# A change to a kernel

A Trainium2 kernel in raw Bass. Each change is traced through the code before it is run; then its result is given, and at the end why.

## The inputs

From the reference program:

~~~python
D_MODEL = 1024
BATCH = 1
SEQ = 256
DEPTH = 2
MEM_LEN = 256
EPS = 1e-6
GLA_HEADS = 4
GLA_DV = 96
GLA_DK = 48
GLA_QK = GLA_HEADS * GLA_DK
GLA_WIDTH = GLA_HEADS * GLA_DV
GLA_GATE_RANK = 16
GLA_TAU = 16.0
GLA_CHUNK = 64
CONV_WIDTH = 256
CONV_K = 3
MLA_HEADS = 6
MLA_NOPE = 64
MLA_ROPE = 32
MLA_V = 64
MLA_Q_RANK = 256
MLA_KV_RANK = 256
MLA_WIDTH = MLA_HEADS * MLA_V
ROPE_BASE = 10000.0
Q_BLOCK = 128
D_MIX = GLA_WIDTH + CONV_WIDTH + MLA_WIDTH
MEM_HEADS = 4
MEM_HEAD_DIM = 128
MEM_INNER = MEM_HEADS * MEM_HEAD_DIM
IN_SPLITS = (GLA_QK, GLA_QK, GLA_WIDTH, GLA_GATE_RANK, GLA_WIDTH,
             CONV_WIDTH, CONV_WIDTH, CONV_WIDTH, CONV_WIDTH,
             MLA_Q_RANK, MLA_KV_RANK, MLA_ROPE, MLA_WIDTH)
IN_WIDTH = sum(IN_SPLITS)
N_A_LAYERS = DEPTH // 2
N_B_LAYERS = DEPTH - N_A_LAYERS
D_FF = 2816
RMS_EPS = 1e-6
S5_GROUP_CH = 16
S5_GROUPS = D_MODEL // S5_GROUP_CH
S5_STATE = 64
DT_MIN = 0.001
DT_MAX = 0.1
N_HEADS = 16
HEAD_DIM = D_MODEL // N_HEADS
def setup_inputs(seed=0):
    out = dict(first_inputs(seed))
    for name, value in second_inputs(seed + 1).items():
        if name != "x":
            out[name + "_2"] = value
    return out
def setup_inputs(seed=0):
    import zlib
    import numpy as np
    out = dict(_drawn_inputs(seed))
    spreads = {}
    factors = {'gla_b_gate': 8.0,
     'gla_norm': 4.701,
     'mla_q_norm': 8.0,
     'mla_kv_norm': 8.0,
     'norm_xattn': 8.0,
     'norm_mem': 8.0,
     'ffn1_norm_2': 4.89,
     'mix_norm_2': 6.037,
     'ffn2_norm_2': 5.372,
     's5_a_re_2': 64.0,
     's5_a_im_2': 2.713,
     's5_log_dt_2': 2.806,
     's5_b_re_2': 3.773,
     's5_b_im_2': 3.841,
     's5_c_re_2': 3.835,
     's5_c_im_2': 3.807,
     'kv_norm_2': 8.0,
     'k_norm_cmp_2': 31.417,
     'k_norm_slc_2': 8.0,
     'k_norm_win_2': 8.0,
     'cmp_pos_k_2': 8.0,
     'q_norm_2': 8.0,
     'cmp_pos_v_2': 8.0}
    for name, (base, spread) in spreads.items():
        noise = np.random.default_rng([zlib.crc32(name.encode()), seed]).standard_normal(out[name].shape)
        drawn = base * np.exp(spread * noise) if base else spread * noise
        out[name] = __import__('jax').numpy.asarray(drawn.astype(out[name].dtype))
    for name, factor in factors.items():
        out[name] = (out[name] * factor).astype(out[name].dtype)
    return out
~~~

## The kernel

This version passes the check below. Parts that the changes do not touch are left out, as marked.

~~~python
import math
from contextlib import ExitStack
import numpy as np
import concourse.bass as bass
from concourse import mybir
F32 = mybir.dt.float32
F32R = mybir.dt.float32r
I32 = mybir.dt.int32
U8 = mybir.dt.uint8
ALU = mybir.AluOpType
ACT = mybir.ActivationFunctionType
AX = mybir.AxisListType
P = 128
SEQ, D, DEPTH = 256, 1024, 2
T = SEQ // P
KT = D // P
# ... lines 17 to 37 left out
FC = 256
NFC = D_FF // FC
GROUPS, STATE, GCH = 64, 64, 16
NJ = GROUPS // 2
NH, HD, NKV = 16, 64, 4
# ... lines 43 to 46 left out
ARENA = 25792
# ... lines 48 to 52 left out
RING = 6
# ... lines 54 to 65 left out
def bc(ap, axis, n):
    a = [list(x) for x in ap.ap]
    a.insert(axis, [0, n])
    return bass.AP(tensor=ap.tensor, offset=ap.offset, ap=a)
class Book:
# ... lines 71 to 76 left out
    def done(self, sem, *labels, frees=()):
        n = self.count[sem] = self.count.get(sem, 0) + 1
        for x in labels:
            assert x not in self.seen, x
            self.seen[x] = (sem, n)
        for bank in frees:
            self.new_frees.setdefault(bank, []).append((sem, n))
        return self.sems[sem], 1
    def when(self, label):
        if not self.final:
            return self.sems["weights_used"], 1
        sem, n = self.values[label]
        return self.sems[sem], n
# ... lines 90 to 94 left out
def build(nc, book, d, out, bias_rows):
    ctx = ExitStack()
    done, when = book.done, book.when
    with ctx:
# ... lines 99 to 108 left out
        f_silu = sb("f_silu", [P, T, FC])
        f_hid = sb("f_hid", [P, T, FC])
        gain = sb("gain", [P, P])
        ident = sb("ident", [P, P])
# ... lines 113 to 118 left out
        arena = sb("arena", [P, ARENA])
        psum = ctx.enter_context(nc.psum_tensor("psum", [P, 8, 512], F32))
# ... lines 121 to 198 left out
        def two_heads(v):
            return v.rearrange("p (a k) -> p a k", a=2)
# ... lines 201 to 209 left out
        for e in ("pe", "act", "dve", "pool"):
            for s in ("setup", "lift", "norm", "acc", "gla", "conv", "mla", "softmax", "mem", "s5", "nsa", "cmp"):
                sem(f"{s}_{e}")
# ... lines 213 to 229 left out
        def split(name, w, width=512):
# ... lines 231 to 264 left out
        def hi_parts(act, end):
            for u in range(conv_next["act"], min(end, N_UNITS)):
                s = u % RING
                act.wait_ge(w_landed[s], 32 * (u // RING + 1))
                if u >= RING:
                    act.wait_ge(used, u - RING + 1)
                nc.scalar.activation(w_hi[:, s, 0:size(u)], w_raw[:, s, 0:size(u)], ACT.Copy).then_inc(hi_ready, 1)
            conv_next["act"] = max(end, conv_next["act"])
        def lo_parts(dve, end):
            for u in range(conv_next["dve"], min(end, N_UNITS)):
                s = u % RING
                dve.wait_ge(hi_ready, u + 1)
                nc.vector.tensor_tensor(w_lo[:, s, 0:size(u)], w_raw[:, s, 0:size(u)],
                                        w_hi[:, s, 0:size(u)].bitcast(F32), ALU.subtract).then_inc(lo_ready, 1)
            conv_next["dve"] = max(end, conv_next["dve"])
# ... lines 280 to 282 left out
        def take(pe, pool, name):
            b = pools[pool][turn[pool] % len(pools[pool])]
            turn[pool] += 1
            free_bank(pe, b, name)
            return b
        def free_bank(pe, b, name):
            if b in holder and book.final:
                assert holder[b] in book.frees, holder[b]
                for s, n in book.frees[holder[b]]:
                    pe.wait_ge(sems[s], n)
            holder[b] = name
# ... lines 294 to 299 stand in the diff
            k, kts = x_first, sum(units[u][1] for u in range(first, first + n_units))
            for u in range(first, first + n_units):
                s = u % RING
# ... lines 303 to 327 left out
        def chunk_end(name):
            return chunks[name][0] + chunks[name][1]
        def pe_lift(pe, tag, src, n, ready, pairs=None, pool=None):
            for f in range(n // 2) if pairs is None else pairs:
# ... lines 332 to 338 left out
                last.then_inc(*done("lift_pe", f"{tag}.turned{f}"))
        def act_lift(act, tag, n, g, first=0, pairs=None):
            for f in range(n // 2) if pairs is None else pairs:
                act.wait_ge(*when(f"{tag}.turned{f}"))
# ... lines 343 to 366 left out
        def act_squares(act, tag, src, i, width, ready, junk_free):
            for x in ([] if callable(ready) else list(ready)) + list(junk_free):
                act.wait_ge(*when(x))
            for t in range(T):
                if callable(ready):
                    act.wait_ge(*when(ready(t)))
# ... lines 373 to 376 left out
        def dve_mean(dve, tag, i, n, width, ready):
            dve.wait_ge(*when(ready))
# ... lines 379 to 394 left out
        def act_root_table(act, tag, after):
            for x in after:
                act.wait_ge(*when(x))
            nc.scalar.activation(ssq[:, 119:120], ident[:, 0:1], ACT.Sqrt).then_inc(*done("norm_act", f"{tag}.table"))
        def act_norm(act, tag, i, ready, junk_free=()):
# ... lines 400 to 404 left out
        def dve_residual(dve, tag, names, before={}):
# ... lines 406 to 427 left out
        def pe_turn(pe, tag, j, job):
# ... lines 429 to 435 left out
            last.then_inc(*done("softmax_pe", f"{tag}.turned{j}"))
        def act_exp(act, tag, j, job):
            for i in range(2):
                act.wait_ge(*when(f"{tag}.max{j}"))
                if j >= len(job["slots"]):
                    act.wait_ge(*when(f"{tag}.turned{j - len(job['slots'])}"))
                nk = job["nk"]
                src = slot(j, job, 0)[:, i, 0:nk] if job["bias"] is not None else bank(f"{tag}.s{j}")[:, i * SEQ:i * SEQ + nk]
# ... lines 444 to 483 left out
        def pool_attend(pool, tag, jobs):
            for j, job in enumerate(jobs):
                pool.wait_ge(*when(f"{tag}.g{j}"))
                p = slot(j, job, 1)[:, :, 0:job["nk"]]
                nc.gpsimd.tensor_tensor(p, p, bc(soft[:, j % len(job["slots"]), 1, 1, :], 2, job["nk"]), ALU.mult
                                        ).then_inc(*done("softmax_pool", f"{tag}.p{j}.1"))
        def act_turned(act, tag, j, job):
            act.wait_ge(*when(f"{tag}.turned{j}"))
            if j >= len(job["slots"]):
                act.wait_ge(*when(f"{tag}.pv{j - len(job['slots'])}"))
# ... lines 494 to 503 stand in the diff
                if j in between:
                    between[j]()
                pe_turn(pe, tag, j, jobs[j])
                if j >= 1:
                    pe.wait_ge(*when(f"{tag}.pt_sb{j - 1}"))
                    pv(pe, j - 1).then_inc(*done("softmax_pe", f"{tag}.pv{j - 1}"))
            pe.wait_ge(*when(f"{tag}.pt_sb{n - 1}"))
            pv(pe, n - 1).then_inc(*done("softmax_pe", f"{tag}.pv{n - 1}"))
        def act_attend(act, tag, jobs, between={}):
            n = len(jobs)
            m = AHEAD
            for j in range(m):
                act_exp(act, tag, j, jobs[j])
            for j in range(n):
                if j + m < n:
                    act_exp(act, tag, j + m, jobs[j + m])
                if j in between:
                    between[j]()
                act_turned(act, tag, j, jobs[j])
        def dve_attend(dve, tag, jobs, between={}):
            n = len(jobs)
            m = AHEAD
            for j in range(m):
                dve_max(dve, tag, j, jobs[j])
            for j in range(n):
                if j in between:
                    between[j]()
                dve_scale(dve, tag, j, jobs[j])
                if j + m < n:
                    dve_max(dve, tag, j + m, jobs[j + m])
        def mla_jobs(l):
            jobs = []
# ... lines 536 to 546 left out
        def mem_jobs(l):
            jobs = []
# ... lines 549 to 566 left out
        def small_loads(eng, first):
            n = [0]
            def gain_row(r, src, c=0):
                if src.shape[-1] >= P:
                    src = src.rearrange("l (k p) -> (l k) p" if len(src.shape) == 2 else "(k p) -> k p", p=P)
                else:
                    src = src.rearrange("(k p) -> k p", k=1)
# ... lines 574 to 588 left out
            for r, name in enumerate(("q_norm", "k_norm_cmp", "k_norm_slc", "k_norm_win")):
                src = d[name][0] if name == "q_norm" else d[name]
# ... lines 591 to 612 left out
        def pool_setup(pool):
            def step(ins, label):
                ins.then_inc(*done("setup_pool", label))
                pool.wait_ge(*when(label))
# ... lines 617 to 644 left out
        def pool_zero(pool, l):
            if l:
                pool.wait_ge(*when(f"mla{l - 1}.sm.pv5"))
            for b, x in ((la, "la"), (qd, "qd"), (ki, "ki"), (ke, "ke"), (am, "am"), (qdz[0], "q0"), (qdz[1], "q1")):
                if l and x == "q0":
                    pool.wait_ge(*when(f"mem{l - 1}.sm.pv3"))
                nc.gpsimd.memset(b, 0.0).then_inc(*done("setup_pool", f"zero_{x}{l}"))
        def pe_setup(pe):
            pe.wait_ge(loads["gains_first"], GAIN_LOADS_FIRST * 16)
            pe.wait_ge(*when("ident"))
# ... lines 655 to 675 left out
        def dve_rope_tables(dve):
            def step(ins, label):
                ins.then_inc(*done("setup_dve", label))
                dve.wait_ge(*when(label))
# ... lines 680 to 685 left out
            step(nc.vector.tensor_tensor(ang, freq, bc(pos_f, 2, 16), ALU.mult), "rope_ang")
            step(nc.vector.tensor_scalar(k, ang, 1 / (2 * math.pi), MAGIC, ALU.mult, ALU.add), "rope_k0")
            step(nc.vector.tensor_scalar(k, k, MAGIC, None, ALU.subtract), "rope_k")
            step(nc.vector.scalar_tensor_tensor(r, k, -c1, ang, ALU.mult, ALU.add), "rope_r1")
            step(nc.vector.scalar_tensor_tensor(r, k, -c2, r, ALU.mult, ALU.add), "rope_r2")
            step(nc.vector.scalar_tensor_tensor(r, k, -c3, r, ALU.mult, ALU.add), "rope_r3")
# ... lines 692 to 694 left out
            step(nc.vector.scalar_tensor_tensor(r, rope_cs[:, 1], math.pi / 2, k, ALU.add, ALU.add), "rope_c0")
# ... lines 696 to 699 left out
        def pe_mem_lift(pe, l, pairs):
            pe.wait_ge(loads["x"], 16 * (l + 1))
            pe_lift(pe, f"memx{l}", nat(mix), KT, lambda f: ["ident"], pairs=pairs)
# ... lines 703 to 706 left out
        def pe_mem_kv(pe, l):
            if l == 0:
                pe_mem_lift(pe, l, range(KT // 2))
# ... lines 710 to 720 stand in the diff
                                                   src(t, 2 * a + i), ident[:])
                last.then_inc(*done("lift_pe", f"{tag}.headed{a}"))
        def heads_out(eng, who, tag, dst, n, width, label, scale=None, pairs=None):
            for a in range(n // 2) if pairs is None else pairs:
                eng.wait_ge(*when(f"{tag}.headed{a}"))
                o, i = dst[0:width, 2 * a:2 * a + 2, :], bank(f"{tag}.hb{a}")[0:width, :].rearrange("p (a k) -> p a k", a=2)
# ... lines 727 to 730 left out
                ins.then_inc(*done(f"lift_{who}", f"{label}{a}", frees=(f"{tag}.hb{a}",)))
# ... lines 732 to 877 left out
        def pe_gla_d(pe, l):
            for nm, src in (("q", qd), ("k", ki)):
# ... lines 880 to 885 left out
                last.then_inc(*done("gla_pe", f"gla{l}.{nm}turned"))
# ... lines 887 to 914 left out
        def dve_gla_e(dve, l, between={}):
# ... lines 916 to 968 left out
        def pool_gla_out(pool, l):
# ... lines 970 to 975 left out
            nc.gpsimd.tensor_tensor(g8, g8, bc(gnorm, 1, 8), ALU.mult).then_inc(*done("gla_pool", f"gla{l}.o_gain1"))
# ... lines 977 to 1054 left out
        def dve_mla_up(dve, l):
# ... lines 1056 to 1058 left out
            def rotate(tag, x1, x2, shape, o1, o2, ready):
# ... lines 1060 to 1073 left out
                nc.vector.tensor_tensor(o1, f[0], f[1], ALU.subtract).then_inc(*done("mla_dve", f"{tag}.o0"))
                nc.vector.tensor_tensor(o2, f[2], f[3], ALU.add).then_inc(*done("mla_dve", f"{tag}.o1"))
# ... lines 1076 to 1085 left out
        def pe_mla(pe, l, between):
            jobs = mla_jobs(l)
            def pv(pe, j):
# ... lines 1089 to 1102 left out
        def dve_mla_gate(dve, l, t):
            dve.wait_ge(*when(f"mla{l}.sm.r{3 * t + 2}"))
            g = cols("mgate", t).rearrange("p (a k) -> p a k", a=MLA_H)
            nc.vector.tensor_tensor(g, g, bc(mla_r[:, t], 2, MLA_V), ALU.mult).then_inc(*done("mla_dve", f"mla{l}.gate{t}"))
        def dve_mla_out(dve, l):
            a = GLA_W + CW
            dve_mla_gate(dve, l, 1)
            for t in range(T):
                dve.wait_ge(*when(f"mla{l}.gate{t}"))
                dve.wait_ge(*when(f"mla{l}.sm.pv{3 * t + 2}"))
# ... lines 1113 to 1204 left out
        def pe_mem(pe, l):
            jobs = mem_jobs(l)
# ... lines 1207 to 1210 left out
            def pv(pe, j):
# ... lines 1212 to 1229 left out
        def act_mem(act, l):
# ... lines 1231 to 1245 left out
            act_attend(act, f"mem{l}.sm", mem_jobs(l),
                       between={1: lambda: hi_parts(act, chunk_end(name) + 1), 2: lambda: hi_parts(act, chunk_end(name) + 2)})
            for t in range(T):
                act.wait_ge(*when(f"mem{l}.sm.pv{2 * t + 1}"))
# ... lines 1250 to 1259 left out
        def dve_mem(dve, l):
# ... lines 1261 to 1269 left out
            dve_attend(dve, f"mem{l}.sm", mem_jobs(l),
                       between={j: lambda n=n: lo_parts(dve, chunk_end(f"wq{l}.0") + n) for j, n in ((2, 1), (3, 2))})
# ... lines 1272 to 1307 left out
        def sp_ffn(sp, f):
            w_in, w_out = ffn_rows(f)
            u0 = ffn_first[f]
            def step_in(u, s0, c):
                for k in range(4):
# ... lines 1313 to 1315 left out
                    for i in range(2):
                        src = w_in[(2 * k + i) * P:(2 * k + i + 1) * P, :].rearrange("p (x n) -> p x n", x=2)
                        sp.dma_start(w_raw[:, s, i * 512:(i + 1) * 512].rearrange("p (x n) -> p x n", x=2),
                                     src[:, :, bass.ds(c * FC, FC)]).then_inc(w_landed[s], 16)
# ... lines 1320 to 1338 left out
        def pe_ffn(pe, f, lifted=0, hooks={}, next_lift=None):
# ... lines 1340 to 1358 left out
            def out_unit(u, s, k, first):
                pe.wait_ge(lo_ready, u + 1)
                for t in range(T):
                    xh, xl = f_hi[:, k, t * P:(t + 1) * P], f_lo[:, k, t * P:(t + 1) * P]
                    whi, wlo = w_hi[:, s, :], w_lo[:, s, :]
                    for x, w in ((xh, whi), (xh, wlo), (xl, whi)):
                        for n in range(2):
                            last = nc.tensor.matmul(psum[:, FF_ACC[2 * t + n], :], x, w[:, n * 512:(n + 1) * 512],
                                                    start=(first and w is whi and x is xh), stop=False,
                                                    skip_group_check=True)
# ... lines 1369 to 1503 left out
        def dve_ffn(dve, f, first=None, early=None, lifted=0, hooks={}, next_lift=None, next_weights=True, in_tail=None):
# ... lines 1505 to 1511 left out
            def hidden(c):
# ... lines 1513 to 1517 left out
                for t in range(T):
                    b = FF_FIRST[t] if isinstance(c, int) and c == 0 else t
                    nc.vector.scalar_tensor_tensor(f_hid[:, t, :], psum[:, b, FC:2 * FC], rstd[:, i + t:i + t + 1],
                                                   f_silu[:, t, :], ALU.mult, ALU.mult).then_inc(hid_done, 1)
            def hidden_lo(c, hi=f_hi, lo=f_lo):
                dve.wait_ge(fhi_done, c + 11 * f)
                nc.vector.tensor_tensor(lo[:, :, :], psum[:, 6, :].rearrange("p (a k) -> p a k", a=2),
                                        hi[:, :, :].bitcast(F32), ALU.subtract).then_inc(flo_done, 1)
# ... lines 1526 to 1586 left out
        NC4 = SEQ // L4
        HJ = NJ // 2
        s5_E = area("s5_E", NJ, 2, P, at=common)
        s5_D = area("s5_D", NJ, 2, P)
        s5_T = area("s5_T", NJ, L4, 2 * GCH)
        s5_cos = area("s5_cos", NJ // 4, 4 * NC4)
        s5_sT = area("s5_sT", 6, NJ)
        s5_sin = area("s5_sin", NJ // 4, 4 * NC4, at=areas["sm_p"][0])
        E0, D0, T0 = areas["s5_E"][0], areas["s5_D"][0], areas["s5_T"][0]
        half_e = NJ * P
        s5_par = area("s5_par", 16, P, at=E0 + half_e + 1024)
# ... lines 1598 to 1609 left out
        t_iota = area("t_iota", NC4, at=sum(areas["s5_cos"]) - NC4)
        pads = ((area("pad0r", HJ, L4, 2 * GCH, at=E0 + half_e), area("pad0i", HJ, L4, 2 * GCH)),
                (area("pad1r", HJ, L4, 2 * GCH, at=areas["s5_cos"][0]), area("pad1i", HJ, L4, 2 * GCH, at=T0 + 2048)))
        g_rows = [arena[:, areas[x][0]:areas[x][0] + 512] for x in ("pad0r", "pad1r")]
        half_pi, one = gain[:, 124:125], gain[:, 125:126]
        coef = area("coef", 2, 4 * NC4, at=0)
        s5_rows = area("s5_rows", SEQ)
        s5_diag = area("s5_diag", T, P)
        s5_row_both = area("s5_row_both", SEQ + NC4, at=areas["s5_rows"][0])
        s5_row_by_s = s5_row_both[:, SEQ:SEQ + NC4]
        u_by_s = w_raw[:, 2:4, :].rearrange("p a (s x) -> p a s x", s=L4)
        u_by_j = w_raw[:, 4:6, :].rearrange("p a (j x) -> p a j x", j=4)
# ... lines 1622 to 1629 stand in the diff
        sg = sm_p.rearrange("p a b c -> p a (b c)")
        for a in range(2):
            load_sem(f"s5u{a}")
            load_sem(f"s5v{a}")
        def pool_s5_loads(pool):
            pool.wait_ge(*when("mla1.mix1"))
            pool.wait_ge(*when("gla1.mix"))
            for i, nm in enumerate(("s5_a_re", "s5_a_im")):
# ... lines 1638 to 1640 left out
        def pool_s5(pool):
            pool.wait_ge(*when("final.h11"))
            for i, nm in enumerate(("s5_b_re", "s5_b_im")):
# ... lines 1644 to 1646 left out
            for i, nm in enumerate(("s5_c_re", "s5_c_im")):
                pool.dma_start(c_nat[:, i], d[nm][0].rearrange("g h p -> (g h) p").rearrange("(t r) p -> r t p", r=P)
                               ).then_inc(loads["s5b"], 16)
            def step(ins, label):
                ins.then_inc(*done("s5_pool", label))
                pool.wait_ge(*when(label))
# ... lines 1653 to 1666 left out
            def rotate(tag, out_re, out_im, x_re, x_im, y_re, y_im, shape, sign):
                t0, t1 = [s5_tmp[:, i].rearrange("p (j h) -> p j h", h=shape) for i in range(2)]
                for i, (o, a, b, f) in enumerate(((out_re, x_re, x_im, ALU.subtract if sign > 0 else ALU.add),
                                                  (out_im, x_im, x_re, ALU.add if sign > 0 else ALU.subtract))):
                    nc.gpsimd.tensor_tensor(t0, a, y_re, ALU.mult).then_inc(*done("s5_pool", f"{tag}.a{i}"))
# ... lines 1672 to 1676 left out
            for h2 in range(2):
# ... lines 1678 to 1682 left out
                for i in range(2):
                    nc.gpsimd.memset(pads[h2][i], 0.0).then_inc(*done("s5_pool", f"s5.pad0{h2}{i}"))
# ... lines 1685 to 1703 left out
            pool.dma_start(bias_rows[:, 0:SHIFTED], bc(bias_r[0:NH, 0:SKEW + 1], 1, SHIFTED)).then_inc(loads["bias_out"], 16)
# ... lines 1705 to 1707 left out
            for r in range(L4):
                for h2 in range(2):
                    js = slice(HJ * h2, HJ * h2 + HJ)
                    ar, ai = bc(s5_sT[:, 4, js], 2, 2 * GCH), bc(s5_sT[:, 5, js], 2, 2 * GCH)
                    o = [s5_D[:, js, i, 2 * GCH * r:2 * GCH * (r + 1)] for i in range(2)]
                    x = [s5_D[:, js, i, 2 * GCH * (r - 1):2 * GCH * r] if r else c_base[i][:, js] for i in range(2)]
                    rotate(f"s5.D{r}{h2}", o[0], o[1], x[0], x[1], ar, ai, 2 * GCH, -1)
                if r == 1:
                    pool.wait_ge(*when("s5.Gt1"))
                    step(nc.gpsimd.iota(t_iota, pattern=[[1, NC4]], base=0, channel_multiplier=0,
                                        allow_small_or_imprecise_dtypes=True), "s5.iota")
# ... lines 1719 to 1725 stand in the diff
            move_u(pool, 1, U_MOVES[11:16], "s5v")
            pool.wait_ge(*when("s5.rows"))
            for a in range(2):
                pool.wait_ge(loads[f"s5u{a}"], U_DONE[a][0])
                pool.wait_ge(loads[f"s5v{a}"], U_DONE[a][1])
# ... lines 1731 to 1748 stand in the diff
                pool_y_lo(pool, k)
        def pool_y_lo(pool, k):
            pool.wait_ge(*when(f"s5.hi{k}"))
            nc.gpsimd.tensor_tensor(x_lo[:, k, :], y_gelu[k], x_hi[:, k, :].bitcast(F32), ALU.subtract
                                    ).then_inc(*done("s5_pool", f"s5.lo{k}"))
# ... lines 1754 to 1765 left out
        def act_s5_params_3(act):
            act.wait_ge(*when("s5.turned"))
# ... lines 1768 to 1771 left out
        def pool_s5_params(pool, part):
            def step(ins, label):
                ins.then_inc(*done("s5_pool", label))
                pool.wait_ge(*when(label))
# ... lines 1776 to 1811 left out
        def pe_s5_params(pe):
# ... lines 1813 to 1817 left out
            nc.tensor.transpose(psum[0:NH, b, 256:256 + NBUCKET], rel_nat[0:NBUCKET, :], ident[0:NBUCKET, 0:NBUCKET]
                                ).then_inc(*done("s5_pe", "s5.turned"))
# ... lines 1820 to 1857 left out
        def s5_angles(eng, ops, sem, n):
# ... lines 1859 to 1867 left out
            ops.tensor_scalar(k, t, MAGIC, MAGIC, ALU.add, ALU.subtract).then_inc(*done(sem, f"s5.round{n}"))
            eng.wait_ge(*when(f"s5.round{n}"))
            ops.tensor_tensor(t, t, k, ALU.subtract).then_inc(*done(sem, f"s5.frac{n}"))
# ... lines 1871 to 1909 left out
        def pe_s5(pe):
# ... lines 1911 to 1922 left out
            def drive(q):
                pe.wait_ge(*when(f"s5.us{q}"))
                b = take(pe, "S", f"s5.bu{q}")
                for i in range(2):
                    for j in range(4):
                        last = nc.tensor.matmul(psum[:, b, i * 256 + j * NC4:i * 256 + (j + 1) * NC4], s5_E[:, 4 * q + j, i, :], u4[q][j],
                                                start=True, stop=True)
                last.then_inc(*done("s5_pe", f"s5.bu{q}"))
            def y_turn(q):
                pe.wait_ge(*when(f"s5.yc{q}"))
                b = take(pe, "A", f"s5.ytb{q}")
                for r in range(L4):
                    for x in range(2):
                        half = slice(NC4 * x, NC4 * x + NC4)
                        last = nc.tensor.matmul(psum[half, b, r * NC4:(r + 1) * NC4], y_chunk[q][half, r * NC4:(r + 1) * NC4],
                                                ident[half, half], start=True, stop=True)
# ... lines 1939 to 1941 left out
            for q in range(KT):
                b = take(pe, "A", f"s5.yb{q}")
                y = [psum[NC4 * x:NC4 * x + NC4, b, 0:256].rearrange("p (r a k) -> p r a k", r=L4, a=2) for x in range(2)]
                for j in BY_HALF:
                    last = nc.tensor.matmul(y[j // 2][:, :, j % 2, :], u4[q][j], s5_T[:, 4 * q + j].rearrange("p r h -> p (r h)"),
                                            start=(j % 2 == 0), stop=False, skip_group_check=True)
# ... lines 1948 to 1958 stand in the diff
                if q % 2 and q >= 3:
                    pe_y_nat(pe, q // 2 - 1)
            y_turn(KT - 1)
            pe_chunk(pe, "glu.0", lifted="s5", after={7: lambda: pe_y_nat(pe, 3)})
            pe_chunk(pe, "glu.1", after={6: lambda: pe_ffn_lift(pe, 1, [0]), 8: lambda: pe_ffn_lift(pe, 1, [1])})
        def pe_y_nat(pe, f):
            pe.wait_ge(*when(f"s5.gelu{2 * f + 1}"))
            b = take(pe, "T", f"s5.ynb{f}")
            for t in range(T):
                for c in range(2):
                    last = nc.tensor.transpose(psum[:, b, (2 * t + c) * P:(2 * t + c + 1) * P],
                                               y_gelu[2 * f + c][:, t * P:(t + 1) * P], ident[:])
# ... lines 1971 to 2030 left out
        def dve_turned(dve, f):
            dve.wait_ge(lo_ready, ffn_first[0] + 66)
            dve.wait_ge(*when(f"s5x.turned{f}"))
# ... lines 2034 to 2039 left out
        def dve_s5(dve):
# ... lines 2041 to 2044 left out
            for t in range(T):
                nc.vector.tensor_scalar(s5_diag[:, t], ident[:], rstd[:, 60 + t:61 + t], None, ALU.mult).then_inc(*done("s5_dve", f"s5.diag{t}"))
            dve.wait_ge(*when("s5.row"))
            nc.vector.tensor_copy(s5_row_both, bank("s5.rowb")[:, 0:SEQ + NC4]).then_inc(*done("s5_dve", "s5.rows", frees=("s5.rowb",)))
            dve.wait_ge(*when("s5.rows"))
            def scale_u4(q):
# ... lines 2051 to 2053 left out
                u = u_by_j[:, q // 4, :, (q % 4) * NC4:(q % 4 + 1) * NC4]
                nc.vector.tensor_tensor(u, u, bc(s5_row_by_s, 1, 4), ALU.mult).then_inc(*done("s5_dve", f"s5.us{q}"))
            for q in range(4):
                scale_u4(q)
            def products(q):
                dve.wait_ge(*when(f"s5.bu{q}"))
# ... lines 2060 to 2066 stand in the diff
                                            ).then_inc(*done("s5_dve", f"s5.m{q}.{i}", frees=((f"s5.bu{q}",) if i else ())))
            products(0)
            for q in range(KT):
                m = turned[q % 2]
                dve.wait_ge(*when(f"s5.m{q}.1"))
                nc.vector.tensor_tensor(m[:, 0, 0], m[:, 0, 0], m[:, 1, 1], ALU.add).then_inc(*done("s5_dve", f"s5.w{q}.0"))
                nc.vector.tensor_tensor(m[:, 0, 1], m[:, 0, 1], m[:, 1, 0], ALU.subtract).then_inc(*done("s5_dve", f"s5.w{q}.1"))
                dve.wait_ge(*when(f"s5.coef{q + 1}"))
                for i in range(2):
                    dve.wait_ge(*when(f"s5.w{q}.1"))
                    nc.vector.tensor_tensor_scan(m[:, 1, i], coef[:, q % 2], m[:, 0, i], 0.0, ALU.mult, ALU.add
# ... lines 2078 to 2088 left out
            for c in range(2):
# ... lines 2090 to 2093 left out
                for t in range(T):
# ... lines 2095 to 2103 left out
                    nc.vector.tensor_tensor(hv, hv, x, ALU.add).then_inc(*done("s5_dve", f"s5.h{c}{t}"))
        def dve_y(dve, k):
# ... lines 2106 to 2108 left out
            nc.vector.scalar_tensor_tensor(uT[k], uT[k], gcol["d_skip"][:, k:k + 1], y, ALU.mult, ALU.add
# ... lines 2110 to 2119 left out
        def sp_s5(sp):
            sp.wait_ge(lo_ready, ffn_first[0] + 66)
            for a in range(2):
# ... lines 2123 to 2129 stand in the diff
        top[0] = common
        kTz = area("kTz", 8, 2, SEQ)
        vn = area("vn", T, 2, NKV * HD)
# ... lines 2133 to 2161 left out
        def pool_kv(pool):
            def step(ins, label):
                ins.then_inc(*done("nsa_pool", label))
                pool.wait_ge(*when(label))
# ... lines 2166 to 2215 left out
        def pe_kv_hidden(pe):
# ... lines 2217 to 2220 left out
            for x in range(2):
                pe.wait_ge(*when(f"cmp.src{x}1"))
# ... lines 2223 to 2249 left out
        def pe_kv_last(pe):
# ... lines 2251 to 2253 left out
            nc.tensor.transpose(psum[:, b, 0:NKV * NCMP], kc_nat[0:NKV * NCMP].rearrange("p a d -> p (a d)"),
                                ident[0:NKV * NCMP, 0:NKV * NCMP]).then_inc(*done("cmp_pe", "cmp.kt"))
        def act_kv(act):
# ... lines 2257 to 2263 left out
            for t in range(T):
                nc.scalar.activation(sn[:, t].rearrange("p g (a x) -> p g a x", a=2),
                                     bc(bank(f"kv.0.t{t}").rearrange("p (g x) -> p g x", x=HD), 2, 2), ACT.Copy, scale=r(t)
                                     ).then_inc(*done("acc_act", f"kv.0.src{t}", frees=(f"kv.0.t{t}",)))
# ... lines 2268 to 2278 left out
            for f in range(2):
                for s in range(2):
# ... lines 2281 to 2283 left out
                    nc.scalar.activation(src2[HD:P, s, 2 * f:2 * f + 2, 0:SEQ - 1], b[HD:P, :, 1:SEQ], ACT.Copy
                                         ).then_inc(*done("cmp_act", f"cmp.src{s}{f}", frees=(f"cmp.sb{s}{f}",)))
# ... lines 2286 to 2294 left out
        def act_kv_hidden(act):
            act.wait_ge(*when("cmp.hid"))
            hb = bank("cmp.hb")
            nc.scalar.activation(posb, hb[:, 60:60 + P + 1:P], ACT.Copy).then_inc(*done("cmp_act", "cmp.posb"))
# ... lines 2299 to 2302 left out
            nc.scalar.activation(hid_v[:, :, :, 0:NCMP], bc(hb[:, P:P + 60].rearrange("p (g c) -> p g c", g=NKV), 2, QPK),
                                 ACT.Gelu_apprx_tanh, bias=posb[:, 1:2]).then_inc(*done("cmp_act", "cmp.hid_v", frees=("cmp.hb",)))
# ... lines 2305 to 2341 left out
        def dve_kv_first(dve):
# ... lines 2343 to 2345 left out
            nc.vector.tensor_reduce(ssq[:, RI_K:RI_K + 16], ksq, AX.X, ALU.add).then_inc(*done("nsa_dve", "nsa.kss"))
# ... lines 2347 to 2353 left out
        def dve_kv_rest(dve):
            dve_mean(dve, "cmp.k", RI_KC, 1, HD, "cmp.sq")
            dve.wait_ge(*when("nsa.hm"))
            for x in range(2):
                src = bank("cmp.ob")[:, P + x * HD:P + (x + 1) * HD]
                nc.vector.tensor_tensor(vcz[:, 8 * x:8 * x + 8, :], bc(src, 1, 8), bc(head_mask, 2, HD), ALU.mult
# ... lines 2360 to 2363 left out
        def nsa_jobs():
            assert SEQ // 64 <= 8 and SEQ <= 512
            jobs = []
            for t in range(T):
                for a in range(NH // 2):
                    for br in range(2):
                        nk = P * (t + 1)
                        jobs.append(dict(
                            nk=nk, scale=HD ** -0.5, gate=gate[:, t, 2 * a:2 * a + 2, br + 1],
                            q=[qT[HD * i:HD * i + HD, a, t * P:(t + 1) * P] for i in range(2)],
                            k=[kTz[HD * i:HD * i + HD, NKV * br + a // 2, i, 0:nk] for i in range(2)], by_rows=True,
                            late=None, bias=BT[:, 2 * a:2 * a + 2, SEQ - nk:SEQ], slots=slots_nsa, ready=[], a=a, t=t, br=br))
            return jobs
# ... lines 2377 to 2379 left out
            sp_units(sp, ffn_first[2] + 66, ffn_first[3])
        def pe_nsa(pe):
            pe_chunk(pe, "qg.0", lifted="qx", after={2: lambda: pe_lift(pe, "qx", nat(h), KT, h_ready("ff2"), pairs=[2, 3])})
# ... lines 2383 to 2393 stand in the diff
                                            kcTz[:, :, NCMP * (a // 2):NCMP * (a // 2) + n_blocks(t)], start=True, stop=True)
                last.then_inc(*done("cmp_pe", f"cmp.s{t}"))
            o_banks = [[take(pe, "A", f"nsa.o{t}{x}") for x in range(2)] for t in range(T)]
            jobs = nsa_jobs()
            def pv(pe, j):
                job = jobs[j]
                a, t, nb = job["a"], job["t"], job["nk"] // P
                for i in range(2):
                    for kb in range(nb):
                        last = nc.tensor.matmul(
                            psum[HD * i:HD * i + HD, o_banks[t][a // 4], (a % 4) * P:(a % 4 + 1) * P],
                            vn[:, kb, job["br"], HD * (a // 2):HD * (a // 2) + HD], slot(j, job, 2)[:, i * nb + kb, :],
                            start=False, stop=True, skip_group_check=True)
                return last
            def compressed_turn():
                for t in range(T):
                    pe.wait_ge(*when(f"cmp.p{t}"))
                    b = take(pe, "T", f"cmp.ptb{t}")
                    for x in range(2):
                        last = nc.tensor.transpose(psum[:, b, x * P:(x + 1) * P],
                                                   xc[:, t, 8 * x:8 * x + 8, :].rearrange("p h c -> p (h c)"), ident[:])
                    last.then_inc(*done("cmp_pe", f"cmp.pt{t}"))
            def compressed_out():
                pe.wait_ge(*when("cmp.pT1"))
                pe.wait_ge(*when("cmp.vc1"))
                for t in range(T):
                    for a in range(NH // 2):
# ... lines 2421 to 2427 stand in the diff
        def act_nsa(act):
            act_lift(act, "qx", KT, gcol["mix_norm1"])
            hi_parts(act, chunk_start("qg.0") + RING)
            act_norm(act, "qn", RI_QN, ["ff2.h11"], ["kvn.sq1"])
            act.wait_ge(*when("qn.rstd"))
            for c, (first, n) in enumerate(Q_HEADS):
                if c < 2:
                    hi_parts(act, chunk_end(f"qg.{c}") + RING - 1)
                act.wait_ge(used, chunk_end(f"qg.{c}"))
                for t in range(T):
                    r = rstd[:, RI_QN + t:RI_QN + t + 1]
                    b = bank(f"qg.{c}.t{t}")
                    nc.scalar.activation(q_nat2[:, t, HD * first:HD * (first + n)], b[:, 0:HD * n], ACT.Copy, scale=r
                                         ).then_inc(*done("nsa_act", f"nsa.q{c}{t}", frees=((f"qg.{c}.t{t}",) if c < 2 else ())))
                if c < 2:
                    act_root(act, f"nsa.q{c}", q_rows(c)[0], q_rows(c)[1])
# ... lines 2444 to 2455 stand in the diff
                nc.scalar.activation(x, x, ACT.Exp).then_inc(*done("cmp_act", f"cmp.e{t}"))
            def compressed_turned():
                for t in range(T):
# ... lines 2459 to 2465 stand in the diff
                    nc.scalar.activation(x_hi[:, 4 * x:4 * x + 4, t * P:(t + 1) * P],
                                         bank(f"nsa.o{t}{x}").rearrange("p (a k) -> p a k", a=4), ACT.Copy
                                         ).then_inc(*done("nsa_act", f"nsa.hi{t}{x}"))
# ... lines 2469 to 2471 left out
        def dve_nsa(dve):
            dve_lift(dve, "qx", KT, gcol["mix_norm1"], pairs=[1, 2, 3])
            lo_parts(dve, chunk_start("qg.0") + RING)
            dve_norm(dve, "qn", RI_QN)
            lo_parts(dve, chunk_end("qg.0") + RING - 1)
# ... lines 2477 to 2479 left out
            for c, (first, n) in enumerate(Q_HEADS):
# ... lines 2481 to 2485 left out
                nc.vector.tensor_reduce(ssq[:, i:i + rows], squares[c], AX.X, ALU.add).then_inc(*done("nsa_dve", f"nsa.qss{c}"))
# ... lines 2487 to 2489 left out
                rq = rstd[:, i:i + rows].rearrange("p (t a) -> p t a", t=T)
                for x in ((0, 4), (4, 8)) if c == 0 else ((0, n),):
# ... lines 2492 to 2498 stand in the diff
            for t in range(T):
                n = n_blocks(t)
# ... lines 2501 to 2503 left out
                nc.vector.scalar_tensor_tensor(x, bank(f"cmp.scores{t}")[:, 0:256].rearrange("p (a c) -> p a c", a=NH)[:, :, 0:n],
                                               HD ** -0.5, BT[:, :, first:first + CMP_STRIDE * (n - 1) + 1:CMP_STRIDE],
                                               ALU.mult, ALU.add).then_inc(*done("cmp_dve", f"cmp.x{t}", frees=(f"cmp.scores{t}",)))
                dve.wait_ge(*when(f"cmp.x{t}"))
# ... lines 2508 to 2513 stand in the diff
                    m, r = cm[:, 2 * t], cm[:, 2 * t + 1]
                    def step(ins, label):
                        ins.then_inc(*done("cmp_dve", label))
                        dve.wait_ge(*when(label))
                    dve.wait_ge(*when(f"cmp.e{t}"))
                    step(nc.vector.tensor_reduce(m, x, AX.X, ALU.add), f"cmp.sum{t}")
                    step(nc.vector.reciprocal(r, m), f"cmp.r{t}")
                    dve.wait_ge(*when("nsa.gate1"))
                    step(nc.vector.tensor_tensor(m, r, gate[:, t, :, 0], ALU.mult), f"cmp.g{t}")
# ... lines 2523 to 2529 stand in the diff
                    nc.vector.tensor_tensor(x_lo[:, 4 * x:4 * x + 4, t * P:(t + 1) * P],
                                            bank(f"nsa.o{t}{x}").rearrange("p (a k) -> p a k", a=4),
                                            x_hi[:, 4 * x:4 * x + 4, t * P:(t + 1) * P].bitcast(F32), ALU.subtract
# ... lines 2533 to 2539 left out
        def sp_units(sp, first, last):
            for u in range(first, last):
                src, per, n = units[u]
# ... lines 2543 to 2546 left out
                for i in range(2):
                    half = slice(i * per // 2, (i + 1) * per // 2)
                    sp.dma_start(w_raw[:, s, 0:per * n].rearrange("p (c n) -> p c n", c=per)[:, half], src[:, half]
                                 ).then_inc(w_landed[s], 16)
        @block.sync
        def _(sp):
# ... lines 2553 to 2577 left out
        def _(pool):
# ... lines 2579 to 2591 left out
        def _(pe):
# ... lines 2593 to 2608 left out
        def _(act):
# ... lines 2610 to 2627 left out
        def _(dve):
# ... lines 2629 to 2648 left out
    for _ in range(2):
# ... lines 2650 to 2661 left out
~~~

## The check

Each version is built for the chip and then run in the instruction-level simulator with its race detector on. The run must end, and the outputs must be finite and agree with the reference within bounds. A version can fail by a data race, a semaphore race, a deadlock, NaN or inf, wrong values, a read of memory that it has not written, or a refusal by the build. The simulator fills memory that was never written with NaN and refuses most reads of bytes that still belong to an earlier tile.

## Change 1, to the kernel above

~~~diff
--- before.py
+++ after.py
@@ -294,6 +294,9 @@
             book.new_banks[name] = b
         def bank(name):
             return psum[:, book.banks.get(name, 0), :]
+        def pe_busy(pe, b, n):
+            for _ in range(n):
+                nc.tensor.matmul(two_heads(psum[:, b, 0:2 * P]), ident[:], bc(ident[:], 1, 2), start=True, stop=True)
         def pe_chunk(pe, name, x_first=0, lifted=None, after={}, tiles_last=False, tiles_first=None):
             first, n_units, n = chunks[name]
             banks = [take(pe, "A", f"{name}.t{t}") for t in range(T)]
@@ -494,10 +497,12 @@
             n = 2 * job["nk"] // P
             nc.scalar.activation(slot(j, job, 2)[:, 0:n, :], bank(f"{tag}.pt{j}")[:, 0:n * P].rearrange("p (a k) -> p a k", a=n),
                                  ACT.Copy).then_inc(*done("softmax_act", f"{tag}.pt_sb{j}", frees=(f"{tag}.pt{j}",)))
-        def pe_attend(pe, tag, jobs, pv, between={}):
+        def pe_attend(pe, tag, jobs, pv, between={}, waiting={}):
             n, m = len(jobs), AHEAD + 1
             for j in range(m):
                 pe_scores(pe, tag, j, jobs[j])
+                if j in waiting:
+                    waiting[j]()
             for j in range(n):
                 if j + m < n:
                     pe_scores(pe, tag, j + m, jobs[j + m])
@@ -710,11 +715,15 @@
             pe_chunk(pe, f"memk{l}", lifted=f"memx{l}")
             pe_chunk(pe, f"memv{l}", after={2 * f + 2: lambda f=f: pe_mix_lift(pe, l, [f]) for f in range(KT // 2)})
             pe_heads(pe, f"memk{l}", lambda t, i: mk_nat[:, t, i * P:(i + 1) * P], MEM_H, P, [f"memk{l}.nat1"])
-        def pe_heads(pe, tag, src, n, width, ready):
+        def pe_heads(pe, tag, src, n, width, ready, busy={}):
             for a in range(n // 2):
+                if a in busy:
+                    b = take(pe, "T", f"{tag}.hb{a}")
+                    pe_busy(pe, b, busy[a])
                 for x in ready(a) if callable(ready) else ready if a == 0 else ():
                     pe.wait_ge(*when(x))
-                b = take(pe, "T", f"{tag}.hb{a}")
+                if a not in busy:
+                    b = take(pe, "T", f"{tag}.hb{a}")
                 for i in range(2):
                     for t in range(T):
                         last = nc.tensor.transpose(psum[0:width, b, i * SEQ + t * P:i * SEQ + (t + 1) * P],
@@ -1622,8 +1631,11 @@
         uT = [u_by_s[:, k // 4, :, (k % 4) * NC4:(k % 4 + 1) * NC4] for k in range(KT)]
         u4 = [[u_by_j[:, k // 4, j, (k % 4) * NC4:(k % 4 + 1) * NC4] for j in range(4)] for k in range(KT)]
         turned = [w_raw[:, i, :].rearrange("p (m i n) -> p m i n", m=2, i=2) for i in range(2)]
-        states = [b.rearrange("p t (a c) -> p t a c", a=4) for b in (f_silu, f_hid)]
+        by_cos = [b.rearrange("p t (a c) -> p t a c", a=4) for b in (f_silu, f_hid)]
         dead = [arena[:, E0 + q * 1024:E0 + (q + 1) * 1024] for q in range(KT)]
+        spare = arena[:, E0:E0 + 4096].rearrange("p (t w) -> p t w", t=4)
+        by_sin = {q: (spare[:, 0:2, 768:1024] if q % 2 == 0 else spare[:, 0:2, 256:512] if q == 1 else spare[:, 1:4:2, 256:512]
+                      ).rearrange("p t (a c) -> p t a c", a=4) for q in range(KT)}
         y_chunk = [x[:, 0:256] for x in dead]
         y_gelu = [x[:, 512:512 + SEQ] for x in dead]
         y_nat = [dead[2 * f][:, 0:512].rearrange("p (t n) -> p t n", t=T) for f in range(KT // 2)]
@@ -1719,7 +1731,7 @@
             s5_angles(pool, nc.gpsimd, "s5_pool", 3)
             pool.wait_ge(*when("ff0.o00"))
             for i in range(2):
-                nc.gpsimd.memset(states[i][:, :, :, 0:1], 0.0).then_inc(*done("s5_pool", f"s5.x0{i}"))
+                nc.gpsimd.memset(by_cos[i][:, :, :, 0:1], 0.0).then_inc(*done("s5_pool", f"s5.x0{i}"))
             move_u(pool, 0, U_MOVES[9:16], "s5v")
             pool.wait_ge(*when("s5n.sq1"))
             nc.gpsimd.memset(coef, 0.0).then_inc(*done("s5_pool", "s5.coef0"))
@@ -1731,18 +1743,23 @@
                 for k in range(4 * a, 4 * a + 4):
                     nc.gpsimd.tensor_tensor(uT[k].rearrange("p s c -> p c s"), uT[k].rearrange("p s c -> p c s"),
                                             s5_rows.rearrange("p (c s) -> p c s", s=L4), ALU.mult).then_inc(*done("s5_pool", f"s5.ut{k}"))
+            pool.wait_ge(*when("s5.bu1"))
+            for q in (0, 1, 3):
+                nc.gpsimd.memset(by_sin[q][:, 0, :, 0:1], 0.0).then_inc(*done("s5_pool", f"s5.s0{q}"))
             for q in range(KT):
-                m, x = turned[q % 2], states[q % 2]
+                z = turned[q % 2][:, 1].rearrange("p i (a c) -> p i a c", a=4)[:, :, :, 0:NC4 - 1]
+                c, s = by_cos[q % 2], by_sin[q]
                 pool.wait_ge(*when(f"s5.z{q}.1"))
-                for i, tab in enumerate((s5_cos, s5_sin)):
-                    nc.gpsimd.tensor_tensor(m[:, i], m[:, 1], bc(tab[:, q], 1, 2), ALU.mult).then_inc(*done("s5_pool", f"s5.p{q}.{i}"))
-                pool.wait_ge(*when(f"s5.p{q}.1"))
                 if q >= 2:
                     pool.wait_ge(*when(f"s5.y{q - 2}"))
-                for i in range(2):
-                    a, b = [m[:, c, i if c == 0 else 1 - i].rearrange("p (a c) -> p a c", a=4)[:, :, 0:NC4 - 1] for c in range(2)]
-                    nc.gpsimd.tensor_tensor(x[:, i, :, 1:NC4], a, b, ALU.add if i else ALU.subtract
-                                            ).then_inc(*done("s5_pool", f"s5.x{q}.{i}"))
+                if q == 3:
+                    pool.wait_ge(*when("s5.bu3"))
+                for i, (o, tab) in enumerate(((c, s5_cos), (s, s5_sin))):
+                    w = bc(tab[:, q].rearrange("p (a c) -> p a c", a=4)[:, :, 0:NC4 - 1], 1, 2)
+                    nc.gpsimd.tensor_tensor(o[:, :, :, 1:NC4], z, w, ALU.mult).then_inc(*done("s5_pool", f"s5.p{q}.{i}"))
+                pool.wait_ge(*when(f"s5.p{q}.1"))
+                nc.gpsimd.tensor_tensor(c[:, 0, :, 1:NC4], c[:, 0, :, 1:NC4], s[:, 1, :, 1:NC4], ALU.subtract
+                                        ).then_inc(*done("s5_pool", f"s5.x{q}"))
                 if q >= 3:
                     pool_y_lo(pool, q - 3)
             for k in range(KT - 3, KT):
@@ -1948,11 +1965,12 @@
                 last.then_inc(*done("s5_pe", f"s5.direct{q}"))
                 if q + 2 < KT:
                     drive(q + 2)
-                pe.wait_ge(*when(f"s5.x{q}.1"))
-                for i in range(2):
+                for label, x, i in ((f"s5.p{q}.1", by_cos[q % 2][:, 1], 1), (f"s5.p{q}.1", by_sin[q][:, 0], 1),
+                                    (f"s5.x{q}", by_cos[q % 2][:, 0], 0)):
+                    pe.wait_ge(*when(label))
                     for j in BY_HALF:
-                        last = nc.tensor.matmul(y[j // 2][:, :, j % 2, :], states[q % 2][:, i, j, :], s5_D[:, 4 * q + j, i, :],
-                                                start=False, stop=(i == 1), skip_group_check=True)
+                        last = nc.tensor.matmul(y[j // 2][:, :, j % 2, :], x[:, j, :], s5_D[:, 4 * q + j, i, :],
+                                                start=False, stop=(i == 0), skip_group_check=True)
                 last.then_inc(*done("s5_pe", f"s5.y{q}"))
                 if q >= 1:
                     y_turn(q - 1)
@@ -2060,7 +2078,7 @@
                 if q == 0:
                     dve.wait_ge(*when("s5.sin"))
                 if q >= 2:
-                    dve.wait_ge(*when(f"s5.x{q - 2}.1"))
+                    dve.wait_ge(*when(f"s5.p{q - 2}.1"))
                 bu = bank(f"s5.bu{q}").rearrange("p (a k) -> p a k", a=2)
                 for i, tab in enumerate((s5_cos, s5_sin)):
                     nc.vector.tensor_tensor(turned[q % 2][:, i], bu, bc(tab[:, q], 1, 2), ALU.mult
@@ -2123,7 +2141,7 @@
                 move_u(sp, a, U_MOVES[0:6])
             first = chunk_start("glu.0")
             assert first % RING == 4
-            for u, x in enumerate(("s5.direct3", "s5.direct7", "s5.x6.1", "s5.x7.1", "s5.gelu3", "s5.gelu7")):
+            for u, x in enumerate(("s5.direct3", "s5.direct7", "s5.p6.1", "s5.p7.1", "s5.gelu3", "s5.gelu7")):
                 sp.wait_ge(*when(x))
                 sp_units(sp, first + u, first + u + 1)
             sp_units(sp, first + RING, ffn_first[1])
@@ -2383,11 +2401,13 @@
             pe_chunk(pe, "qg.1")
             pe_chunk(pe, "qg.2")
             pe_heads(pe, "nsa.q", lambda t, i: q_nat2[:, t, i * P:(i + 1) * P], NH // 2, P,
-                     lambda a: [f"nsa.qn{a}"])
-            pe.wait_ge(*when("nsa.qT3"))
-            pe.wait_ge(*when("cmp.kT1"))
+                     lambda a: [f"nsa.qn{a}"], busy={3: 3})
             for t in range(T):
                 b = take(pe, "T", f"cmp.scores{t}")
+                pe_busy(pe, b, 2)
+                if t == 0:
+                    pe.wait_ge(*when("nsa.qT3"))
+                    pe.wait_ge(*when("cmp.kT1"))
                 for a in range(NH // 2):
                     o = psum[:, b, 32 * a:32 * a + 32].rearrange("p (i c) -> p i c", i=2)
                     last = nc.tensor.matmul(o[:, :, 0:n_blocks(t)], qT[:, a, t * P:(t + 1) * P],
@@ -2421,7 +2441,8 @@
                         nc.tensor.matmul(psum[:, o_banks[t][a // 4], (a % 4) * P:(a % 4 + 1) * P],
                                          vcz[:, 2 * a:2 * a + 2, :].rearrange("p i d -> p (i d)"), pcT[:, t, a // 4, :],
                                          start=(a % 4 == 0), stop=True, skip_group_check=True)
-            pe_attend(pe, "nsa.sm", jobs, pv, between={0: compressed_turn, 1: compressed_out})
+            pe_attend(pe, "nsa.sm", jobs, pv, between={0: compressed_turn, 1: compressed_out},
+                      waiting={j: lambda n=n: pe_busy(pe, o_banks[1][1], n) for j, n in enumerate((3, 2, 7))})
             pe.wait_ge(*when("nsa.lo11"))
             pe_chunk(pe, "wo_nsa.0")
             pe_chunk(pe, "wo_nsa.1", after={4: lambda: pe_ffn_lift(pe, 3, [0]), 6: lambda: pe_ffn_lift(pe, 3, [1])})
@@ -2444,12 +2465,13 @@
             q_out = lambda pairs: heads_out(act, "act", "nsa.q", qT, NH // 2, P, "nsa.qT", scale=gcol["qk"][:, 0:1], pairs=pairs)
             q_out(range(2))
             act_root(act, "nsa.q2", q_rows(2)[0], q_rows(2)[1])
-            q_out(range(2, 4))
+            q_out([2])
+            hi_parts(act, chunk_end("qg.2") + RING - 2)
+            q_out([3])
             for t in range(T):
                 nc.scalar.activation(gate[:, t], bank(f"qg.2.t{t}")[:, 3 * HD:3 * HD + 3 * NH].rearrange("p (a x) -> p a x", x=3), ACT.Sigmoid,
                                      scale=rstd[:, RI_QN + t:RI_QN + t + 1]
                                      ).then_inc(*done("nsa_act", f"nsa.gate{t}", frees=(f"qg.2.t{t}",)))
-            hi_parts(act, chunk_end("qg.2") + RING - 1)
             for t in range(T):
                 act.wait_ge(*when(f"cmp.sub{t}"))
                 x = xc[:, t, :, 0:n_blocks(t)]
@@ -2459,7 +2481,7 @@
                     act.wait_ge(*when(f"cmp.pt{t}"))
                     nc.scalar.activation(pcT[:, t], bank(f"cmp.ptb{t}")[:, 0:2 * P].rearrange("p (a k) -> p a k", a=2), ACT.Copy
                                          ).then_inc(*done("cmp_act", f"cmp.pT{t}", frees=(f"cmp.ptb{t}",)))
-            act_attend(act, "nsa.sm", nsa_jobs(), between={0: compressed_turned})
+            act_attend(act, "nsa.sm", nsa_jobs(), between={0: compressed_turned, 24: lambda: hi_parts(act, chunk_end("qg.2") + RING - 1)})
             for t in range(T):
                 act.wait_ge(*when(f"nsa.sm.pv{16 * t + 15}"))
                 for x in range(2):
@@ -2492,7 +2514,7 @@
                     q = qc[:, :, x[0]:x[1], :]
                     nc.vector.tensor_tensor(q, q, bc(rq[:, :, x[0]:x[1]], 3, HD), ALU.mult
                                             ).then_inc(*done("nsa_dve", f"nsa.qn{c + x[0] // 4 if c == 0 else c + 1}"))
-                lo_parts(dve, chunk_end(f"qg.{c}") + RING - 1)
+            lo_parts(dve, chunk_end("qg.1") + RING - 1)
             dve.wait_ge(loads["bias_in"], 16 * P // SHIFTED)
             dve.wait_ge(*when("nsa.xc0"))
             dve.wait_ge(*when("nsa.late"))
@@ -2508,6 +2530,8 @@
                 nc.vector.tensor_reduce(cm[:, 2 * t], x, AX.X, ALU.max).then_inc(*done("cmp_dve", f"cmp.max{t}"))
                 dve.wait_ge(*when(f"cmp.max{t}"))
                 nc.vector.tensor_tensor(x, x, bc(cm[:, 2 * t], 2, n), ALU.subtract).then_inc(*done("cmp_dve", f"cmp.sub{t}"))
+                if t == 0:
+                    lo_parts(dve, chunk_end("qg.2") + RING - 2)
             def compressed_scaled():
                 for t in range(T):
                     x = xc[:, t, :, 0:n_blocks(t)]
@@ -2523,7 +2547,7 @@
                     if t == 0:
                         step(nc.vector.tensor_scalar(m, m, late, None, ALU.mult), "cmp.late")
                     step(nc.vector.tensor_tensor(x, x, bc(m, 2, n_blocks(t)), ALU.mult), f"cmp.p{t}")
-            dve_attend(dve, "nsa.sm", nsa_jobs(), between={0: compressed_scaled})
+            dve_attend(dve, "nsa.sm", nsa_jobs(), between={0: compressed_scaled, 28: lambda: lo_parts(dve, chunk_end("qg.2") + RING - 1)})
             for t in range(T):
                 for x in range(2):
                     dve.wait_ge(*when(f"nsa.hi{t}{x}"))
~~~

### Trace

1. Hunks in order.
- 294: new `pe_busy`, dummy fp32 matmuls into columns 0:256 of a bank.
- 494: `pe_attend` gains `waiting`, called after the first score jobs.
- 710: `pe_heads` gains `busy`; for those `a`, the pool-T `take` comes before the waits.
- 1622: `states` becomes `by_cos` (f_silu, f_hid); new `by_sin` inside arena rows at E0.
- 1719: memset renamed.
- 1731: Pool writes z·cos to `by_cos` and z·sin to `by_sin`; labels `s5.x{q}.{i}` become `s5.x{q}`.
- 1948: PE uses three groups of state matmuls.
- 2060, 2123: waits move from x to p labels.
- 2383, 2421: busy matmuls in NSA; two waits move after a take.
- 2444, 2459, 2492, 2508, 2523: `hi_parts` and `lo_parts` are re-placed.

2. `pe_busy` operands. Output `two_heads(psum[:, b, 0:2 * P])` is [128,2,128], half a bank. The moving operand `bc(ident[:], 1, 2)` is [128,2,128], stationary `ident[:]`, both SBUF fp32. A zero step in a moving read is an ordinary pattern, and 256 columns fit one bank. Legal. `ident` was awaited in `pe_setup`.

3. `waiting` in `pe_attend`: does it damage `o_banks[1][1]`? The bank comes from `take`, whose `free_bank` waits for the former holder's readers. The busy matmuls run during the first score jobs, before `between={..., 1: compressed_out}`. For t=1, a=4 that block issues `start=(a % 4 == 0)`, clearing the bank's bits; a=5..7 then find clear bits and overwrite. The Trainium skill's PSUM page states that `first_mm` clears the bits of the whole 2 KiB bank and that matmuls complete in program order. The junk vanishes before any accumulating `pv`. If AHEAD is small, index 2 is simply never reached.

4. `pe_heads` with `busy={3: 3}`: can the early take deadlock? It waits for an earlier T holder, such as `nsa.q.hb1` or hb2. ACT frees hb0 and hb1 in `q_out(range(2))`, before `act_root(act, "nsa.q2", ...)`; hb2 is freed in `q_out([2])`, which needs `headed2`, already issued by PE. Neither needs PE's a=3. The transposes then overwrite the bank. The scores loop is alike: its takes need at most hb2 and hb3, released by `q_out([2])` and `q_out([3])`, whose transposes precede. `nsa.qT3` and `cmp.kT1` are still awaited before the first score matmul. No cycle.

5. `by_sin` addresses. s5_E is NJ·2·128 = 8192 columns; E of group q is columns 1024q to 1024q+1023, that is `dead[q]`. Even q uses rows 0 and 1, columns 768:1024. q=1 uses rows 0 and 1, 256:512. q=3,5,7 use rows 1 and 3, 256:512. Neighbours: `y_chunk` 0:256, `y_gelu` 512:768, `y_nat` columns 0:512 of even rows. Only q=1 meets `y_nat`, on row 0.
Does `y_nat[0]` land while by_sin[1] is in use? It follows the transposes of `pe_y_nat(pe, 0)`, issued at q=3 after y1 and y3 on the in-order PE. Closed.

6. Is E still being read? Rows 0 and 1 are last read by drive(0) and drive(1); Pool does `pool.wait_ge(*when("s5.bu1"))` before any by_sin write. Row 3 is first written at q=3, after the `s5.bu3` wait. drive(3) is issued by PE at q=1, ahead of its wait on `s5.p1.1`; its input `us3` is scaled at the start. Pool at q=3 also waits `s5.y1`, later on PE. No cycle.

7. Zero columns. PE reads all 64 columns of `by_sin[q][:, 0]`. Row 0 at 768 is zeroed by memset q=0, row 0 at 256 by q=1, and row 1 at 256 by q=3. The q=1 product to row 1 writes only `1:NC4`, leaving q=3's zeros intact. The `[:, 1]` halves are read only at `1:NC4`. `by_cos` columns keep the older memset. No unwritten byte is read.

8. Shapes and values. z is `turned[q % 2][:, 1]` as [128,2,4,64], cut to 63; w is [128,4,63] broadcast to [128,2,4,63]; the output `o[:, :, :, 1:NC4]` matches. Three free dimensions fit the ISA's 4-D operand. All is SBUF, so Pool may touch it. c0 = zr·cos, c1 = zi·cos, s0 = zr·sin, s1 = zi·sin. The old states were zr·cos − zi·sin and zi·cos + zr·sin. Now c0 − s1 multiplies D[0], while c1 and s0 each multiply D[1]: the same sum by linearity. `stop=(i == 0)` falls on the last group, and no group restarts the bank.

9. Ordering of the S5 pipeline. PE waits `s5.p{q}.1` before c1 and s0. That count on `s5_pool` includes p.0 and the memsets. The subtract rewrites only c0 after the p.1 wait, disjoint from c1, and PE waits `s5.x{q}` before c0. Pool's next use of a buffer waits `s5.y{q - 2}`: q=2 waits y0, q=3 waits y1 (row 1 is shared with q=1), q=7 waits y5. Row sharing is covered.

10. DVE's `products(q)` now waits `s5.p{q-2}.1`. Does the subtract read `turned`? Its operands are c and s only; Pool no longer writes m. The last read of turned is p.1. SP likewise: `first % RING == 4`, so u=2 goes to slot 0 = turned[0] after p6.1, and u=3 to slot 1 = turned[1] after p7.1. Correct.

11. Weight ring. Q_HEADS[0] has 8 heads, width 512. The gate at `3 * HD` with 48 columns puts the last chunk at 3 heads, width 240; the middle then has 5 heads, width 320. With 1024 columns per slot and eight k-tiles, that gives 2, 3 and 4 tiles per unit: 4, 3 and 2 units. The code that cuts the chunks is left out, so these counts are inferred. Let E be the end of qg.2; E1 = E−2, E0 = E−5.

12. Does qg.2 still get its low parts? The in-loop `lo_parts` is gone until after c=2, which needs qg.2's output. The earlier `lo_parts(dve, chunk_end("qg.0") + RING - 1)` reaches E0+5 = E, exactly all units below E. qg.2 can run with no margin. A middle chunk of four units would leave the last unit of qg.2 missing and hang; the inferred three do not.

13. The following units. ACT at c=1 converts up to E1+5 = E+3, so DVE's `lo_parts` after the loop finds hi_ready E+3. ACT then reaches E+4 after `q_out([2])`: unit E+3 needs used ≥ E−2, true once qg.1 is done, and a slot whose old unit E−3 has its low part. DVE's t=0 `lo_parts` to E+4 waits on that, issued before ACT waits on `cmp.sub0`. No cycle.

14. The last unit E+4 is converted by ACT at j=24 and split by DVE at j=28; there are 2·8·2 = 32 jobs, so both keys fire. ACT at 24 needs used ≥ E−1, long met, and a landed load whose slot was freed by unit E−2. DVE at 28 has already produced the maxima and scales ACT needs at 24. PE needs wo_nsa only after attention. Closed.

15. Stale names: printed users of `states` and `s5.x{q}.1` are all converted; users in left-out lines cannot be checked. The later `kTz` area lies over the same rows, which already hold y_gelu until glu; its first-write wait is left out.

16. Ranking: no certain fault follows. The riskiest new access is `by_sin` in dead E rows, closed by the `s5.bu1`, `s5.bu3` and `s5.y{q - 2}` waits; the main remaining doubt is the exact fit in step 12, which would surface as a hang. Forecast: it passes.

Verdict before the run: it passes the check (chance of passing: 80 in 100).

### Result

The version passed the check. It also gave the right result on a Trainium2 chip.

## Why change 1 passed

A near version deadlocked:

~~~text
DeadlockException: Deadlock detected!
simulate(): machine quiescent with 16 timeline(s) still parked — deadlock:
  core 0 I-10396: parked on SemWait { wait: SyncWait { sync_type: semaphore, id: 145, ant_name: Some("softmax_dve"), wait_mode: sem_ge_imm, wait_value: Some(180), wait_reg: None }, receive_overhead_ns: 4 }
  core 0 I-1065: parked on SemWait { wait: SyncWait { sync_type: semaphore, id: 106, ant_name: Some("weights_hi"), wait_mode: sem_ge_imm, wait_value: Some(338), wait_reg: None }, receive_overhead_ns: 0 }
[cut]
~~~

From that version to this one:

~~~diff
--- before.py
+++ after.py
@@ -2548,5 +2548,5 @@
                         step(nc.vector.tensor_scalar(m, m, late, None, ALU.mult), "cmp.late")
                     step(nc.vector.tensor_tensor(x, x, bc(m, 2, n_blocks(t)), ALU.mult), f"cmp.p{t}")
-            dve_attend(dve, "nsa.sm", nsa_jobs(), between={0: compressed_scaled, 24: lambda: lo_parts(dve, chunk_end("qg.2") + RING - 1)})
+            dve_attend(dve, "nsa.sm", nsa_jobs(), between={0: compressed_scaled, 28: lambda: lo_parts(dve, chunk_end("qg.2") + RING - 1)})
             for t in range(T):
                 for x in range(2):
~~~

The place most easily broken is the pair of ring-tail calls inside attention. ACT, at j=24, first runs `act_exp(act, tag, j + m, jobs[j + m])`, which waits for `max{24+m}`, and only then calls `hi_parts`. DVE runs `between[j]()` before `dve_scale(dve, tag, j, jobs[j])` and `dve_max(dve, tag, j + m, jobs[j + m])`.

With DVE's key also 24, its maxima reach only 23+m when `lo_parts` waits on `hi_ready`. ACT needs max 24+m before it can raise that semaphore, so each queue waits on the other. The near version's message fits: one wait is on `softmax_dve` at 180, the other on `weights_hi` at 338. The instructions are not named by engine; the wait on `softmax_dve` is likely ACT's. `lo_parts` waits for u + 1, so 338 is unit 337, consistent with the single unit left by the earlier `RING - 2` call.

`28: lambda: lo_parts(dve, chunk_end("qg.2") + RING - 1)` lets DVE issue maxima through 27+m first. The rule comes from the code: the consumer's hook must follow the `dve_max` that the producer's hook waits behind. The Trainium skill gives ACT and DVE strict FIFO queues. AHEAD is left out; the hang itself implies that 24+m is below the 32 jobs, since otherwise ACT would skip that `act_exp` and reach its hook.

The trace in hindsight. Step 14 decided the ring tail: it set ACT's key 24 against DVE's 28 and noted that the needed maxima come first. Recounted, DVE has issued them through 27+m where ACT needs 24+m. It did not say how narrow this is: key 24 on DVE leaves them at 23+m and hangs.

Steps 11 and 12 rested on the code that cuts the chunks and on `Q_HEADS`, which are left out; the pass settles that the margin of `lo_parts` suffices, not the inferred 4, 3 and 2 units themselves. Steps 3 and 4 left AHEAD and the size of pool T open, and step 15 left-out uses of old names and the first write of `kTz`; the simulator pass, and separately the chip's right result, showed no fault from them.

To carry over. When producer and consumer work is hung on job indices of two software-pipelined loops, place each hook among its own queue's look-ahead calls, and check that the consumer's hook comes after every item that the producer must receive before its own hook.
